# A change to a kernel

A Trainium2 kernel in raw Bass. Each change is traced through the code before it is run; then its result is given, and at the end why.

## The inputs

From the reference program:

~~~python
D_MODEL = 1024
BATCH = 1
SEQ = 1024
DEPTH = 2
DEC_BATCH = 8
DEC_SEQ = 4
PAST_LEN = 2048
PAGE_SIZE = 128
N_EVEN = (DEPTH + 1) // 2
N_ODD = DEPTH // 2
W_CONV = D_MODEL // 2
CONV_WIDTH = 31
N_HEADS = 8
HEAD_DIM = 64
KV_HEADS = 2
GROUP = N_HEADS // KV_HEADS
W_ATTN = N_HEADS * HEAD_DIM
KV_W = 2 * KV_HEADS * HEAD_DIM
CMP_STRIDE = 16
CMP_BLOCK = 2 * CMP_STRIDE
SEL_BLOCK = 64
N_SEL = 16
WINDOW = 512
Q_BLOCK = 128
W_POOL = D_MODEL
POOL_WINDOWS = (2, 4, 8, 16)
N_POOL_GROUPS = 4
POOL_GROUP_W = W_POOL // N_POOL_GROUPS
POOL_MAX = 16
LN_EPS = 1e-5
NEG_INF = -1e30
SEL_FORCE = 1e9
DEEPNORM_ALPHA = (2 * DEPTH) ** 0.25
DEEPNORM_BETA = (8 * DEPTH) ** -0.25
EVEN_SPLITS = (W_CONV, W_CONV, W_CONV, W_ATTN, KV_W, KV_W, KV_W, 3 * N_HEADS, W_ATTN)
E_IN = 3 * W_CONV + 2 * W_ATTN + 3 * KV_W + 3 * N_HEADS
kernel_name = 'hybrid_conv_nsa_pool_decoder_step'
~~~

The reference program's inputs, by name, type and shape:

~~~text
x_prompt: float32 [1, 1024, 1024]
x_sample: float32 [8, 4, 1024]
cache_kv_cmp: float32 [1, 160, 128, 2, 2, 64]
cache_kv_sel: float32 [1, 160, 128, 2, 2, 64]
state_win_kv: float32 [1, 8, 512, 2, 2, 64]
state_conv: float32 [1, 8, 30, 512]
state_pool: float32 [1, 8, 15, 1024]
page_table: int32 [8, 16]
w_in_even: float32 [1, 1024, 3352]
w_cmp: float32 [1, 32, 2, 2, 64]
conv_w: float32 [1, 31, 512]
conv_b: float32 [1, 512]
conv_ln_g: float32 [1, 512]
conv_ln_b: float32 [1, 512]
w_out_even: float32 [1, 1024, 1024]
w_in_odd: float32 [1, 1024, 2048]
w_pool_grp: float32 [1, 4, 256, 256]
pool_scale: float32 [1, 1024]
w_out_odd: float32 [1, 1024, 1024]
ln_g: float32 [2, 1024]
ln_b: float32 [2, 1024]
~~~

## The kernel

This version passes the check below. Parts that the changes do not touch are left out, as marked.

~~~python
from contextlib import ExitStack
import numpy as np
import concourse.bass as bass
from concourse import mybir
F32 = mybir.dt.float32
F32R = mybir.dt.float32r
BF16 = mybir.dt.bfloat16
I32 = mybir.dt.int32
ALU = mybir.AluOpType
ACT = mybir.ActivationFunctionType
AX = mybir.AxisListType.X
P = 128
D = 1024
SEQ = 1024
DB, DS = 8, 4
NSAMP = DB * DS
T = SEQ + NSAMP
CH = T // 3
KT = D // P
NTT = SEQ // P + 1
WC = 512
CW = 31
HD = 64
GROUP = 4
PAST, PAGE = 2048, 128
NPG = PAST // PAGE
CSTR = 16
NCP = SEQ // CSTR - 1
NCS = (PAST + DS) // CSTR - 1
SELB = 64
NBLK = PAST // SELB
NFREE = NBLK - 2
NPICK = 16 - 3
WIN = 512
PMAX = 16
ALPHA = 4.0 ** 0.25
EPS = 1e-5
NEG = -1e30
SCALE = HD ** -0.5
O_VAL, O_GLU, O_AG, O_Q, O_KV, O_G, O_BG = 0, 512, 1024, 1536, 2048, 2816, 2840
E_IN = 3352
UW = CW - 1 + SEQ
US = CW - 1 + DS
VW = PMAX - 1 + SEQ
VS = PMAX - 1 + DS
NM = 26
M_KV, M_Q, M_AG, M_BG = 8, 14, 18, 22
LOW_DVE = (13, 25)
def tok(tt):
    return slice(tt * P, min(tt * P + P, T))
def ntok(tt):
    return min(P, T - tt * P)
def program(nc, x_prompt, x_sample, cache_kv_cmp, cache_kv_sel, state_win_kv, state_conv, state_pool, page_table,
# ... lines 54 to 57 left out
    with ctx:
        ctx.enter_context(nc.allow_non_contiguous_dma("small rows and relayouts"))
        base = (nc.sbuf_base + 31) // 32 * 32
        arena = ctx.enter_context(nc.sbuf_tensor("arena", [P, (206016 + 6368) // 4], F32))
        def at(name, shape, dt, off):
            return nc.alloc_sbuf_tensor_at(name, shape, dt, offset=base + off)
        def sems(*names):
            return [ctx.enter_context(nc.semaphore(n)) for n in names]
        dram = lambda name, shape, dt=F32: nc.dram_tensor(name, shape, dt, kind="Internal").ap()
# ... lines 67 to 69 left out
        PS = ctx.enter_context(nc.psum_tensor("PS", [P, 8, 512], F32))
        XH = at("XH", [P, KT, T], F32R, 0)
        XL = at("XL", [P, KT, T], F32R, 33792)
        XHf, XLf = XH[:].bitcast(F32), XL[:].bitcast(F32)
        Q = at("Q", [P, 4, T], F32, 67584)
        BG = at("BG", [P, 4, T], F32, 84480)
        KV = at("KV", [P, 6, T], F32, 101376)
        U = at("U", [P, 4, UW + DB * US], F32, 126720)
        AG = [at(f"AG{i}", [P, T], F32, o) for i, o in enumerate((126720, 132032, 193632, 197856))]
        Y = at("Y", [P, 4, T], F32, 147936)
        WRAW = at("WRAW", [P, 2, KT, P], F32, 164832)
        WH = at("WH", [P, 2, KT, P], F32R, 173024)
        WL = at("WL", [P, 2, KT, P], F32R, 181216)
        SIG = at("SIG", [P, T], F32, 189408)
        CTMP = at("CTMP", [P, 8, 256], F32, 193632)
        AB = at("AB", [P, 2, 2, 256], F32, 201824)
        WB = at("WB", [P, 32, 256], F32, 67584)
        XC = at("XC", [P, 2, 2048], F32, 147936)
        XIN = at("XIN", [P, 3, D], F32, 101376)
        ROWS = at("ROWS", [34, 512], F32, 101376 + 12288)
        WCR = at("WCR", [32, 256], F32, 101376 + 14336)
        PSR = at("PSR", [8, P], F32, 101376 + 15360)
        STC = at("STC", [120, 2, 512], F32, 101376 + 15872)
        cur = [206528]
        def const(name, shape, dt=F32):
            n = int(np.prod(shape[1:])) * (2 if dt == BF16 else 4)
            t = at(name, shape, dt, cur[0])
            cur[0] += (n + 31) // 32 * 32
            return t
# ... lines 99 to 101 left out
        SM = const("SM", [P, 208])
        ULAST_AT = cur[0]
        ULAST = const("ULAST", [P, 4, 62])
        idxf = const("idxf", [P, 40])
        idx = const("idx", [P, 32], I32)
        GTOK_AT = cur[0]
        GTOK = const("GTOK", [P, NTT, 24])
        KCT = const("KCT", [P, 2, 64])
        STAT = const("STAT", [P, 48])
        EPSC = const("EPSC", [P, 1])
        assert cur[0] <= 206016 + 6368, cur[0]
        VC = at("VC", [64, P], F32, ULAST_AT)
        CWT = SM[:, 0:136].rearrange("p (i k) -> p i k", i=4)
        WCT = SM[:, 136:200].rearrange("p (x j) -> p x j", x=2)
        PSC = SM[:, 200:208]
# ... lines 117 to 128 left out
        (s_dve, s_pool, s_out, s_gd) = sems("s_dve", "s_pool", "s_out", "s_gd")
# ... lines 130 to 135 left out
        UROW = at("UROW", [32, 2, 512], F32, 189408)
        G = at("G", [24, T], F32, 202304)
        SMP = at("SMP", [P, 2, DS, DB], F32, GTOK_AT)
        NSQ = 7
        SQ = at("SQ", [P, NSQ, CH], F32, 136256)
        RSTD = at("RSTD", [P, CH], F32, 136256 + NSQ * CH * 4)
        LN_BANK = ((6, 7, 6), (7, 6, 7))
        TM = at("TM", [P, NTT, 768], F32, 164832)
        def x_rows(tt):
            return xp_rows[tok(tt), :] if tt < NTT - 1 else xs_rows
# ... lines 146 to 165 left out
        def flat(banks):
            return banks.rearrange("p a c -> p (a c)")
        def samples(tile_cols):
            return tile_cols.rearrange("p (b t) -> p b t", b=DB)
# ... lines 170 to 221 left out
        def load_w(sp, m):
            at_col = 0
            for c, n in mm_cols(m):
                sp.dma_start(WRAW[:, m % 2, :, at_col:at_col + n], w_in[:, :, c:c + n]).then_inc(s_raw[m % 2], 16)
                at_col += n
        def low(eng, m):
            n = 24 if m == NM else P
            eng.wait_ge(s_wh, m + 1)
            eng.tensor_tensor(WL[:, m % 2, :, 0:n], WRAW[:, m % 2, :, 0:n], WH[:, m % 2, :, 0:n].bitcast(F32),
                              ALU.subtract).then_inc(s_wl, 1)
        def pool_program(po):
            k = [0]
            def link(ins):
                k[0] += 1
                ins.then_inc(s_pool, 1)
                po.wait_ge(s_pool, k[0])
# ... lines 238 to 247 left out
            def gather(n):
                b, hf = n // 2, n % 2
                if n >= 2:
                    po.wait_ge(s_xcfree, n - 1)
                o = 8 + 8 * hf + b
                po.indirect_dma_start(out=XC[:, n % 2, :], out_offset=None, in_=cmp_halves,
                                      in_offset=bass.IndirectOffsetOnAxis(ap=idx[:, o:o + 1], axis=0))\
                    .then_inc(s_xc[n % 2], 16)
# ... lines 256 to 281 left out
            def high(m):
                act.wait_ge(s_raw[m % 2], raw_need[m])
                if m >= 2:
                    act.wait_ge(s_mm, m - 1)
                n = 24 if m == NM else P
                act.activation(WH[:, m % 2, :, 0:n], WRAW[:, m % 2, :, 0:n], ACT.Copy).then_inc(s_wh, 1)
# ... lines 288 to 324 left out
            def square(n):
                c, i = n // 4, n % 4
                act.wait_ge(s_yc, c + 1)
                if n >= NSQ:
                    act.wait_ge(s_sqr, n - NSQ + 1)
                act.activation(SQ[:, n % NSQ, :], Y[:, i, c * CH:c * CH + CH], ACT.Square).then_inc(s_sq, 1)
            def deviation(c):
                act.wait_ge(s_sqr, 4 * c + 4)
                if c:
                    act.wait_ge(s_yn, 4 * c)
                act.activation(RSTD[:, :], PS[:, LN_BANK[1][c], 0:CH], ACT.Sqrt, bias=EPSC[:, :]).then_inc(s_stdc, 1)
# ... lines 336 to 367 left out
            def link(ins):
                k[0] += 1
                ins.then_inc(s_dve, 1)
                v.wait_ge(s_dve, k[0])
# ... lines 372 to 398 left out
            def glu(i):
                v.wait_ge(s_ev, 2 + 2 * i + 2)
                v.tensor_tensor(U[:, i, CW - 1:UW], U[:, i, CW - 1:UW], SIG[:, 0:SEQ], ALU.mult)
                us = samples(U[:, i, UW:])[:, :, CW - 1:US]
                link(v.tensor_tensor(us, us, SIG[:, SEQ:T].rearrange("p (b t) -> p b t", b=DB), ALU.mult))
                v.tensor_copy(ULAST[:, i, 0:CW - 1], U[:, i, SEQ:UW])
                v.tensor_copy(ULAST[:, i, CW - 1:].rearrange("p (b t) -> p b t", b=DB), us).then_inc(s_u, 1)
# ... lines 406 to 528 left out
            def product(slot, mcols):
                b0 = 3 * slot
                for kk in range(KT):
                    for n, (w, x) in enumerate(((WH, XH), (WH, XL), (WL, XH))):
                        for c in range(3):
                            ins = pe.matmul(PS[0:mcols, b0 + c, 0:CH], w[:, slot, kk, 0:mcols], x[:, kk, c * CH:(c + 1) * CH],
                                            start=(kk == 0 and n == 0), stop=(kk == KT - 1 and n == 2))
                return ins
            def mean(c):
                if c == 2:
                    pe.wait_ge(s_yc, 1)
                for i in range(4):
                    ins = pe.matmul(PS[:, LN_BANK[0][c], 0:CH], meanm[:, :], Y[:, i, c * CH:(c + 1) * CH], start=(i == 0),
                                    stop=(i == 3))
                ins.then_inc(s_mean, 1)
            def variance(c):
                if c == 0:
                    pe.wait_ge(s_yc, 2)
                elif c == 1:
                    pe.wait_ge(s_yc, 3)
                else:
                    pe.wait_ge(s_stdc, 1)
                for i in range(4):
                    pe.wait_ge(s_sq, 4 * c + i + 1)
                    pe.matmul(PS[:, LN_BANK[1][c], 0:CH], meanm[:, :], SQ[:, (4 * c + i) % NSQ, :], start=(i == 0),
                              stop=(i == 3)).then_inc(s_sqr, 1)
            def one(m):
                pe.wait_ge(s_wl, m + 1)
                pe.wait_ge(s_ev, m + 1)
                product(m % 2, 24 if m == NM else P).then_inc(s_mm, 1)
# ... lines 559 to 599 left out
        PRS = at("PRS", [P, GROUP, SEQ], F32, 16896)
        PRW = at("PRW", [P, GROUP, WIN + P], F32, 50688)
        PRC = at("PRC", [P, GROUP, 64], F32, 60928)
        PT = at("PT", [P, 2, 512], F32, 61952)
        MASKC = at("MASKC", [P, SEQ], BF16, 200800)
        MASKW = at("MASKW", [P, WIN + P], BF16, 202848)
        NMX, DEN, RCP = (STAT[:, 12 * i:12 * i + 12] for i in range(3))
        CMPB, SELBR, WINB = 0, 1, 2
        UNITS = [(qt, gp, br) for qt in range(SEQ // P) for gp in range(2) for br in (SELBR, WINB, CMPB)]
        NP = 2 * len(UNITS)
        NO = 2 * (SEQ // P)
        QBD = at("QBD", [P, DB, 32], F32, 122496)
        SE = at("SE", [P, 64], F32, 124320)
        GR = SE[:, 0:6].rearrange("p (a c) -> p a c", a=2)
        TCOL = SE[:, 6:7]
# ... lines 615 to 617 left out
        EMX, ENM, EDN, ERC = (SE[:, 27 + 4 * i:31 + 4 * i] for i in range(4))
        TI = at("TI", [P, 8], I32, 124320 + 256)
        NEWM = at("NEWM", [P, 2, NSAMP], F32, 124608)
        PTN = at("PTN", [NSAMP, 2, 64], F32, 124864)
        LOW = at("LOW", [P, 8], F32, 125376)
        GSM = at("GSM", [P, P], F32, 125408)
        KCA = at("KCA", [P, DB, 256], F32, 101376)
        KCB = [at("KCB0", [P, 4, 256], F32, 192480), at("KCB1", [P, 4, 256], F32, 196576)]
        KCTS = at("KCTS", [P, 4, 2, P], F32, 159488)
        LT = at("LT", [P, NFREE, NFREE], F32, 114048)
        RG = at("RG", [P, NFREE, NFREE], F32, 192480)
        RE = at("RE", [P, NFREE, NFREE], F32, 196096)
        RING = at("RING", [P, 2, 4096], F32, 126720)
        KTS = at("KTS", [P, 2, 512], F32, 114048)
        SS = at("SS", [P, PAST + NSAMP], F32, 192480)
        SW = at("SW", [P, WIN + NSAMP], F32, 204128)
        PTS = at("PTS", [P, 16, 64], F32, 159488)
        PTW = at("PTW", [P, 4, 64], F32, 163584)
        M128, PC, PTC, OS = (TM[:, 2 * i:2 * i + 2, 512:640] for i in range(4))
        M32, CNT, SCR = (TM[:, 2 * i:2 * i + 2, 256:288] for i in range(3))
        def window(b):
            return TM[:, 4 * (b % 2):4 * (b % 2) + 4, 0:256]
        (s_qbd, s_kab, s_gr, s_wc0, s_wc1, s_kc, s_cnm, s_cex, s_pcn, s_pcg, s_rank, s_snm, s_eex, s_ern, s_esc, s_pvb, s_lt,
         s_gsm2, s_xf, s_xe) = sems(
            "s_qbd", "s_kab", "s_gr", "s_wc0", "s_wc1", "s_kc", "s_cnm", "s_cex", "s_pcn", "s_pcg", "s_rank", "s_snm", "s_eex",
            "s_ern", "s_esc", "s_pvb", "s_lt", "s_gsm2", "s_xf", "s_xe")
        s_wc = [s_wc0, s_wc1]
        s_ring = sems("s_ring0", "s_ring1")
        def key_tiles(u):
            qt, _, br = UNITS[u]
            return {SELBR: list(range(qt + 1)), WINB: list(range(max(0, qt - 4), qt + 1)), CMPB: [0]}[br]
        def nkeys(u):
            return NCP if UNITS[u][2] == CMPB else P * len(key_tiles(u))
        def banks_each(u):
            return -(-nkeys(u) // 512)
        def probs(u, x, k0, n):
            return {SELBR: PRS, WINB: PRW, CMPB: PRC}[UNITS[u][2]][:, x, k0:k0 + n]
        def mask_of(u):
            qt, _, br = UNITS[u]
            n = nkeys(u)
            if br == CMPB:
                return mask_cmp[:, 56 - 8 * qt:56 - 8 * qt + NCP]
            if br == WINB and qt >= 4:
                return MASKW[:, :]
            return MASKC[:, SEQ - n:SEQ]
        PV_PARTS = 4
        SAMPLE = [(("kca",), 12000, 0)]
        for a in range(2):
            SAMPLE += [(("kct", a), 2500, 600), (("take", ("kct", a)), 700, 0)]
        SAMPLE += [(("csc",), 1300, 1600), (("cmax",), 900, 0), (("cexp",), 1200, 0), (("cnorm",), 1200, 0),
                   (("gs",), 1300, 600), (("take", ("gs",)), 700, 0),
                   (("pct",), 1500, 300), (("take", ("pct",)), 500, 0)]
        SAMPLE += [(("rank", a, n), 2500, 0) for a in range(2) for n in range(3)]
        for gi in range(4):
            for i in range(5):
                for b in (2 * gi, 2 * gi + 1):
                    first = i == 0 and b == 2 * gi
                    SAMPLE += [(("kt", b, i), (24000 if gi else 2500) if first else 1300, 600), (("take", ("kt", b, i)), 700, 0)]
                SAMPLE += [(("sc", gi, i), 1300, 700), (("take", ("sc", gi, i)), 700, 0)]
            SAMPLE += [(("new", gi), 1300, 500), (("take", ("new", gi)), 500, 0),
                       (("low", gi), 900, 0), (("sexp", gi), 800, 0), (("srec", gi), 3000, 0), (("sscale", gi), 400, 0)]
            for i in range(3):
                SAMPLE += [(("pt", gi, i), 1300 if i else 4000, 700), (("take", ("pt", gi, i)), 700, 0)]
            SAMPLE += [(("pv", gi, k), 0 if k else 1300, 1600) for k in range(PV_PARTS)]
            if gi < 3:
                SAMPLE.append((("gather", gi + 1), 0, 0))
            SAMPLE.append((("take", ("pv", gi, PV_PARTS - 1)), 700, 0))
            if gi % 2:
                SAMPLE += [(("ot", gi // 2), 1300, 300), (("take", ("ot", gi // 2)), 500, 0)]
        BANK7 = [x[1] for x, _, _ in SAMPLE if x[0] == "take"]
        BANK7.insert(2, ("csc",))
        filled = {x: n + 1 for n, x in enumerate(BANK7)}
        def emptied(x):
            if x == ("csc",):
                return s_cex, 2
            return s_xe, filled[x] - (filled[x] > filled[("csc",)])
        ORDER = []
        turn_unit, unit_last_turn, scores_end = [], {}, {}
        todo = [(u, i) for u in range(len(UNITS)) for i in range(len(key_tiles(u)))]
        at_ns, pair, since, later, to_exp, to_rcp, scaled = 0, 0, 0, [], [], [], -1
        nxt_sample, sample_at = 0, SAMPLE[0][1]
        LAG = 5000
        while pair < NP or todo or nxt_sample < len(SAMPLE):
            if pair == NP and not todo:
                at_ns = max(at_ns, sample_at)
            while nxt_sample < len(SAMPLE) and sample_at <= at_ns:
                x, _, cost = SAMPLE[nxt_sample]
                ORDER.append(x)
                at_ns += cost
                nxt_sample += 1
                if nxt_sample < len(SAMPLE):
                    sample_at = at_ns + SAMPLE[nxt_sample][1]
            if pair == NP and not todo:
                ORDER += later
                later = []
                continue
            u, i = todo[0] if todo else (len(UNITS), 0)
# ... lines 715 to 717 left out
            if ready and (since < 2 or not slot_free):
                ORDER.append(("T", len(turn_unit), u, i))
                turn_unit.append(u)
                unit_last_turn[u] = len(turn_unit) - 1
                todo.pop(0)
# ... lines 723 to 725 left out
            else:
                ORDER.append(("S", pair))
                at_ns += nkeys(pair // 2) * 2 + 150
                if pair % 2:
                    scores_end[pair // 2] = at_ns
                to_exp = [pair]
                pair += 1
                since = 0
                turned_branch = False
            ORDER += [("E", p) for p in exp_now] + [("C", p) for p in rcp_now]
            scaled = max([scaled] + rcp_now)
            if pair == NP and to_exp:
                ORDER += [("C", p) for p in to_rcp] + [("E", NP - 1), ("C", NP - 1)]
                scaled, to_exp, to_rcp = NP - 1, [], []
            ORDER += later
            later = [("O", u // 3)] if turned_branch else []
            if pair == NP and not todo:
                ORDER.append(("F",))
        NB = 4
        row_bank, row_waits, holder, nxt = [], [], {}, 0
        for j in range(2 * NP):
            n = banks_each(j // 4)
            nxt = (nxt + n - 1) // n * n % NB
            row_waits.append(max(holder.get(nxt + i, -1) for i in range(n)))
            row_bank.append(nxt)
            for i in range(n):
                holder[nxt + i] = j
            nxt = (nxt + n) % NB
        def scores_of(p, h):
            u, b0 = p // 2, row_bank[2 * p + h]
            return flat(PS[:, b0:b0 + banks_each(u), :])[:, 0:nkeys(u)]
        def stat(p, h):
            return 2 * (p % 6) + h
        def evac_count(t):
            return (s_pted, t // 2 + 1) if t % 2 == 0 else (s_ptea, t // 2 + 1)
        def rows_of(b):
            return slice(32 * (b % 4), 32 * (b % 4) + 32)
        def grp_rows(gi):
            return slice(64 * (gi % 2), 64 * (gi % 2) + 64)
        def pe_attention(pe):
            pending = [None]
            def values(t, u, i):
                qt, gp, br = UNITS[u]
                pe.wait_ge(*evac_count(t))
                first = br == SELBR and i == 0
                n = 2 * qt + gp
                if first and n:
                    pe.wait_ge(s_om, n)
                kt = key_tiles(u)[i]
                for h in range(2):
                    hb = HD * h
                    v, rows = {SELBR: (TM[:, kt, 384 + hb:384 + hb + HD], P), WINB: (TM[:, kt, 640 + hb:640 + hb + HD], P),
                               CMPB: (VC[0:NCP, hb:hb + HD], NCP)}[br]
                    ins = pe.matmul(PS[hb:hb + HD, 6, 256 * gp:256 * gp + 256], v, PT[0:rows, t % 2, 256 * h:256 * h + 256],
                                    start=first, stop=(br == CMPB))
                ins.then_inc(s_pv, 1)
            def flush():
                if pending[0]:
                    values(*pending[0])
                pending[0] = None
            def bank7_free(x):
                if filled[x] > 1:
                    pe.wait_ge(*emptied(BANK7[filled[x] - 2]))
            def sample(x):
                if x[0] == "kct":
                    bank7_free(x)
                    pe.wait_ge(s_kc, x[1] + 1)
                    for j in range(4):
                        ins = pe.transpose(PS[:, 7, j * P:j * P + NCS], KCA[0:NCS, 4 * x[1] + j, 0:P], ident[0:NCS, 0:NCS])
                    ins.then_inc(s_xf, 1)
                elif x[0] == "csc":
                    bank7_free(x)
                    pe.wait_ge(s_qbd, 1)
                    for b in range(DB):
                        ins = pe.matmul(PS[rows_of(b), 7, b // 4 * P:b // 4 * P + NCS], QBD[:, b, :], KCTS[:, b % 4, b // 4, 0:NCS],
                                        start=True, stop=True)
                    ins.then_inc(s_xf, 1)
                elif x[0] == "gs":
                    bank7_free(x)
                    pe.wait_ge(s_gsm2, 1)
# ... lines 806 to 808 left out
                    ins.then_inc(s_xf, 1)
                elif x[0] == "pct":
                    bank7_free(x)
                    pe.wait_ge(s_pcg, 2)
                    for a in range(2):
                        ins = pe.transpose(PS[:, 7, a * P:a * P + P], PC[:, a, :], ident[:, :])
                    ins.then_inc(s_xf, 1)
                elif x[0] == "kt":
                    _, b, i = x
                    bank7_free(x)
# ... lines 819 to 825 left out
                    ins.then_inc(s_xf, 1)
                elif x[0] == "sc":
                    bank7_free(x)
                    for b in (2 * x[1], 2 * x[1] + 1):
                        ins = pe.matmul(PS[rows_of(b), 7, :], QBD[:, b, :], KTS[:, b % 2, :], start=True, stop=True)
                    ins.then_inc(s_xf, 1)
                elif x[0] == "new":
                    bank7_free(x)
                    for n, keys in enumerate((KV[:, 2, SEQ:T], KV[:, 4, SEQ:T])):
                        for b in (2 * x[1], 2 * x[1] + 1):
                            ins = pe.matmul(PS[rows_of(b), 7, n * NSAMP:n * NSAMP + NSAMP], QBD[:, b, :], keys, start=True, stop=True)
                    ins.then_inc(s_xf, 1)
                elif x[0] == "pt":
                    _, gi, i = x
                    r = grp_rows(gi)
# ... lines 841 to 850 left out
                    ins.then_inc(s_xf, 1)
                elif x[0] == "pv":
                    _, gi, part = x
                    if part == 0:
                        bank7_free(("pv", gi, PV_PARTS - 1))
                    terms = []
                    for n in range(23):
                        for b in (2 * gi, 2 * gi + 1):
# ... lines 859 to 866 left out
                            else:
                                p, w = PTC[0:NCS, b // 4, rows_of(b)], KCA[0:NCS, b, P:256]
                            terms.append((n, b, p, w))
                    for n, b, p, w in terms[12 * part:12 * part + 12]:
                        ins = pe.matmul(PS[rows_of(b), 7, 0:P], p, w, start=(n == 0), stop=(n == 22))
                    if part == PV_PARTS - 1:
                        ins.then_inc(s_pvb, 1)
                elif x[0] == "ot":
                    bank7_free(x)
                    pe.transpose(PS[:, 7, 0:P], OS[:, x[1], :], ident[:, :]).then_inc(s_xf, 1)
            pe.wait_ge(s_stdc, 3)
            pe.wait_ge(s_gtok, 1)
            pe.wait_ge(s_tm, NTT)
            for ev in ORDER:
                if ev[0] == "S":
                    p = ev[1]
# ... lines 883 to 915 left out
        def evacuate_turn(eng, copy, t, u, sem):
            eng.wait_ge(s_tpt, t + 1)
            if t >= 2:
                eng.wait_ge(s_pv, t - 1)
            rows = NCP if UNITS[u][2] == CMPB else P
            copy(PT[0:rows, t % 2, :], PS[0:rows, 4 + t % 2, :]).then_inc(sem, 1)
        def act_attention(act):
            copy = lambda o, i: act.activation(o, i, ACT.Copy)
            act.wait_ge(s_al, 4)
            def exponential(p):
                u = p // 2
                if u >= 3:
                    act.wait_ge(s_tpt, unit_last_turn[u - 3] + 1)
                for h in range(2):
                    c = stat(p, h)
                    act.wait_ge(s_nm, 2 * p + h + 1)
                    act.activation(probs(u, 2 * (p % 2) + h, 0, nkeys(u)), scores_of(p, h), ACT.Exp, bias=NMX[:, c:c + 1],
                                   scale=-1.0, accum_out=DEN[:, c:c + 1]).then_inc(s_exp, 1)
            def sample(x):
                if x[0] == "cexp":
                    act.wait_ge(s_stored, 1)
                    for a in range(2):
                        act.wait_ge(s_cnm, a + 1)
                        act.activation(PC[:, a, 0:NCS], PS[:, 7, a * P:a * P + NCS], ACT.Exp, bias=ENM[:, a:a + 1], scale=SCALE,
                                       accum_out=EDN[:, a:a + 1]).then_inc(s_cex, 1)
                elif x[0] == "sexp":
                    gi = x[1]
                    r = grp_rows(gi)
                    act.wait_ge(s_snm, gi + 1)
                    for i, t in enumerate((SS, SW)):
                        act.activation(t[r, :], t[r, :], ACT.Exp, bias=ENM[r, 2 + i:3 + i], scale=-1.0,
                                       accum_out=EDN[r, 2 + i:3 + i]).then_inc(s_eex, 1)
                elif x[0] == "take" and x[1][0] in ("kct", "pct", "kt", "pt"):
                    x = x[1]
                    act.wait_ge(s_xf, filled[x] - len([y for y in BANK7[:filled[x]] if y[0] == "pv"]))
                    if x[0] == "kct":
                        ins = copy(KCTS[:, :, x[1], 0:NCS], PS[:, 7, :].rearrange("p (b n) -> p b n", b=4)[:, :, 0:NCS])
                    elif x[0] == "pct":
                        ins = copy(PTC[:, :, :], PS[:, 7, 0:2 * P].rearrange("p (a r) -> p a r", a=2))
                    elif x[0] == "kt":
                        act.wait_ge(s_rank, 2)
                        ins = copy(KTS[:, x[1] % 2, :], PS[:, 7, :])
                    elif x[2] < 2:
                        ins = copy(PTS[:, 8 * x[2]:8 * x[2] + 8, :], PS[:, 7, :].rearrange("p (j r) -> p j r", j=8))
                    else:
                        copy(PTW[:, :, :], PS[:, 7, 0:256].rearrange("p (j r) -> p j r", j=4))
                        ins = copy(PTN[:, :, :], PS[0:NSAMP, 7, 256:384].rearrange("p (j r) -> p j r", j=2))
                    ins.then_inc(s_xe, 1)
            for ev in ORDER:
                if ev[0] == "E":
                    exponential(ev[1])
# ... lines 967 to 971 left out
        def dve_attention(v, link):
            def recip(p):
                c = stat(p, 0)
                d = DEN[:, c:c + 2]
                v.wait_ge(s_exp, 2 * p + 2)
                if UNITS[p // 2][2] == CMPB:
                    link(v.tensor_scalar(d, d, 1e-30, None, ALU.max))
                v.reciprocal(RCP[:, c:c + 2], d).then_inc(s_rc, 1)
            def lowest(out, in0, mask, acc):
                return v.tensor_tensor_reduce(out=out, in0=in0, in1=mask, scale=-SCALE, scalar=1e27, op0=ALU.add, op1=ALU.min,
                                              accum_out=acc)
            def sample(x):
                if x[0] == "kca":
                    v.wait_ge(s_kab, 16 * 5)
                    for a in range(2):
                        k = KCA[0:NCS, 4 * a:4 * a + 4, :]
                        v.tensor_tensor(k, k, KCB[a][0:NCS, :, :], ALU.add).then_inc(s_kc, 1)
                    v.wait_ge(s_kc, 2)
                elif x[0] == "cmax":
                    v.wait_ge(s_stored, 1)
                    v.memset(PC[:, :, NCS:P], 0.0)
                    v.wait_ge(s_xf, filled[("csc",)])
                    for a in range(2):
                        link(v.tensor_reduce(EMX[:, a:a + 1], PS[:, 7, a * P:a * P + NCS], AX, ALU.max))
                        v.tensor_scalar(ENM[:, a:a + 1], EMX[:, a:a + 1], -SCALE, None, ALU.mult).then_inc(s_cnm, 1)
                elif x[0] == "cnorm":
                    for a in range(2):
                        v.wait_ge(s_cex, a + 1)
                        link(v.reciprocal(ERC[:, a:a + 1], EDN[:, a:a + 1]))
                        v.tensor_scalar(PC[:, a, 0:NCS], PC[:, a, 0:NCS], ERC[:, a:a + 1], None, ALU.mult).then_inc(s_pcn, 1)
                elif x == ("take", ("gs",)):
                    v.wait_ge(s_gr, 32)
                    link(v.memset(M32[:, :, :], 0.0))
                    v.wait_ge(s_xf, filled[("gs",)])
                    for a in range(2):
                        ins = v.tensor_reduce(SCR[:, a, :], PS[:, 7, a * P:a * P + P].rearrange("p (k e) -> p k e", e=4)[:, :, 0:3],
                                              AX, ALU.add)
                    ins.then_inc(s_xe, 1)
                    for a in range(2):
                        v.tensor_scalar(PC[:, a, :], PC[:, a, :], GR[:, a, 0:1], None, ALU.mult).then_inc(s_pcg, 1)
                    v.wait_ge(s_pcg, 2)
                elif x[0] == "rank":
                    _, a, n = x
                    me = SCR[:, a, 1:1 + NFREE].unsqueeze(2).to_broadcast([P, NFREE, NFREE])
# ... lines 1016 to 1023 left out
                    else:
                        link(v.tensor_reduce(CNT[:, a, 0:NFREE], RG[:, :, :], AX, ALU.add))
                        link(v.tensor_scalar(M32[:, a, 1:1 + NFREE], CNT[:, a, 0:NFREE], NPICK - 0.5, NEG, ALU.is_gt, ALU.mult))
                        v.tensor_copy(M128[:, a, :].rearrange("p (k e) -> p k e", e=4),
                                      M32[:, a, :].unsqueeze(2).to_broadcast([P, NBLK, 4])).then_inc(s_rank, 1)
                        v.wait_ge(s_rank, a + 1)
                elif x[0] == "low":
                    gi = x[1]
                    r = grp_rows(gi)
                    v.wait_ge(*emptied(("new", gi)))
                    v.tensor_reduce(ENM[r, 2:3], LOW[r, 0:5], AX, ALU.min)
                    v.tensor_reduce(ENM[r, 3:4], LOW[r, 5:7], AX, ALU.min).then_inc(s_snm, 1)
                elif x[0] == "srec":
                    r = grp_rows(x[1])
                    v.wait_ge(s_eex, 2 * x[1] + 2)
                    v.reciprocal(ERC[r, 2:4], EDN[r, 2:4]).then_inc(s_ern, 1)
                elif x[0] == "take" and x[1][0] in ("sc", "new", "pv", "ot"):
                    x = x[1]
                    gi = x[1]
                    r, a = grp_rows(gi), gi // 2
                    if x[0] == "pv":
                        v.wait_ge(s_pvb, gi + 1)
                        v.tensor_copy(OS[r, a, :], PS[r, 7, 0:P]).then_inc(s_xe, 1)
                        return
                    v.wait_ge(s_xf, filled[x] - len([y for y in BANK7[:filled[x]] if y[0] == "pv"]))
                    if x[0] == "sc" and x[2] < 4:
                        i = x[2]
                        lowest(SS[r, i * 512:i * 512 + 512].rearrange("p (j n) -> p j n", j=4),
                               PS[r, 7, :].rearrange("p (j n) -> p j n", j=4),
                               M128[r, a, :].unsqueeze(1).to_broadcast([64, 4, P]), LOW[r, i:i + 1]).then_inc(s_xe, 1)
                    elif x[0] == "sc":
                        oldest = PS[r, 7, :].rearrange("p (k n) -> p k n", k=4)[:, :, 0]
                        link(v.tensor_tensor(oldest, oldest, WM4[r, :], ALU.add))
                        lowest(SW[r, 0:WIN], PS[r, 7, :], MASKC[r, 0:WIN], LOW[r, 5:6]).then_inc(s_xe, 1)
                    elif x[0] == "new":
                        lowest(SS[r, PAST:], PS[r, 7, 0:NSAMP], NEWM[r, a, :], LOW[r, 4:5])
                        lowest(SW[r, WIN:], PS[r, 7, NSAMP:2 * NSAMP], NEWM[r, a, :], LOW[r, 6:7]).then_inc(s_xe, 1)
# ... lines 1061 to 1068 left out
            v.wait_ge(s_masks, 1)
            for ev in ORDER:
                if ev[0] == "S":
                    p = ev[1]
# ... lines 1073 to 1093 left out
        def pool_attention(po, link):
            def gather(b):
                po.indirect_dma_start(out=RING[:, b % 2, :], out_offset=None, in_=sel_chunks,
                                      in_offset=bass.IndirectOffsetOnAxis(ap=idx[:, 24 + b:25 + b], axis=0))\
                    .then_inc(s_ring[b % 2], 16)
# ... lines 1099 to 1112 left out
            scaled_pairs = 0
            for ev in ORDER:
                if ev[0] == "C":
                    scaled_pairs += 1
# ... lines 1117 to 1120 left out
                    for h in range(2):
                        c = (GROUP * h + 2 * gp + p % 2) * 3 + br
                        x = probs(u, 2 * (p % 2) + h, 0, nkeys(u))
                        po.tensor_scalar(x, x, RCP[:, stat(p, h):stat(p, h) + 1], GTOK[:, qt, c:c + 1], ALU.mult, ALU.mult)\
                            .then_inc(s_scl, 1)
                elif ev[0] == "sscale":
                    gi = ev[1]
                    r, a = grp_rows(gi), gi // 2
# ... lines 1129 to 1152 left out
        def dve_sample_early(v, link):
# ... lines 1154 to 1165 left out
            new = NEWM[:, :, :].rearrange("p a (b t) -> p (a b) t", t=DS)
            v.tensor_tensor(new, new, NM4.unsqueeze(1).to_broadcast([P, 2 * DB, DS]), ALU.add).then_inc(s_qbd, 1)
            v.wait_ge(s_qbd, 1)
        (s_iota,) = sems("s_iota")
# ... lines 1170 to 1189 left out
        def act_join(act):
            act.wait_ge(s_sc, 2 * NP)
            act_out_weights(act, 0, range(4))
            act.wait_ge(s_done_attn, 1)
            for tt in range(NTT):
                act.activation(XH[:, 4:8, tok(tt)], BG[:, :, tok(tt)], ACT.Copy).then_inc(s_oh, 1)
            act.wait_ge(s_ol, NTT)
            act_out_weights(act, 0, range(4, KT))
        def dve_join(v):
            def low(tt):
                v.wait_ge(s_oh, tt + 1)
                v.tensor_tensor(XL[:, 4:8, tok(tt)], BG[:, :, tok(tt)], XHf[:, 4:8, tok(tt)], ALU.subtract).then_inc(s_ol, 1)
            dve_out_weight(v, 1)
            low(0)
            dve_out_weight(v, 3)
            for tt in range(1, NTT):
                low(tt)
            dve_out_weight(v, 5)
            dve_out_weight(v, 7)
        WOH = at("WOH", [P, KT, D], F32R, 67584)
        WOL = at("WOL", [P, KT, D], F32R, 101376)
        WOR = [at("WOR0", [P, 4, D], F32, 134144), at("WOR1", [P, 4, D], F32, 139520)]
        XR = [at("XR0", [P, 2, D], F32, 150528), at("XR1", [P, 2, D], F32, 155904)]
        R = [at("R0", [P, 3, D], F32, 134144), at("R1", [P, 3, D], F32, 139520)]
        GB = at("GB", [P, 2, D], F32, 189408)
        BST = at("BST", [P, 2, 16], F32, 197600)
        names = ("wor0", "wor1", "wor2", "wor3", "woh", "wol", "wod", "gb", "xr0", "xr1", "y", "res", "var", "std", "nrm", "aff", "xt",
                 "xh", "xl", "st0", "st1", "st2", "rq")
        OUT = dict(zip(names, sems(*[f"s_o_{n}" for n in names])))
        LEFT = dict(wor0=48, wor1=48, wor2=48, wor3=48, woh=KT, wol=KT // 2, gb=32, xr0=16 * 5, xr1=16 * 4, y=NTT, res=NTT, var=NTT, std=NTT,
                    nrm=NTT, aff=NTT, xt=0, xh=0, xl=0, st0=48, st1=48, st2=48, rq=NTT)
        def wait_out(eng, layer, name, value):
            eng.wait_ge(OUT[name], value + (LEFT[name] if layer else 0))
        def wait_wol(eng, layer, kk):
            if layer:
                wait_out(eng, 1, "wol", kk + 1)
            else:
                eng.wait_ge(OUT[("wol", "wod")[kk % 2]], kk // 2 + 1)
        x1_rows = lambda tt: x1_dram[tok(tt), :]
        y_rows = lambda tt: y_prompt[0][tok(tt), :] if tt < NTT - 1 else y_sample.rearrange("b t d -> (b t) d")
        RES_IN = (x_rows, x1_rows)
        RES_OUT = (x1_rows, y_rows)
        W_OUT = (w_out_even[0], w_out_odd[0])
# ... lines 1233 to 1251 left out
        def sp_out_tiles(sp, layer):
            s = OUT
            for tt in range(NTT):
                n = ntok(tt)
                if tt + 2 < NTT:
                    wait_out(sp, layer, "res", tt + 1)
                    sp.dma_start(XR[layer][0:ntok(tt + 2), tt % 2, :], RES_IN[layer](tt + 2)).then_inc(s[f"xr{tt % 2}"], 16)
                wait_out(sp, layer, "aff", tt + 1)
                sp.dma_start(RES_OUT[layer](tt), R[layer][0:n, tt % 3, :]).then_inc(s[f"st{tt % 3}"], 16)
        def sp_out_end(sp, layer):
            for i in range(3):
                wait_out(sp, layer, f"st{i}", 16 * (NTT // 3))
        def act_out_weights(act, layer, kks=range(KT)):
            s = OUT
            for kk in kks:
                extra = kk // 4 if layer == 0 else 0
                wait_out(act, layer, f"wor{kk % 4}", 16 * (kk // 4 + 1 + extra))
                act.activation(WOH[:, kk, :], WOR[layer][:, kk % 4, :], ACT.Copy).then_inc(s["woh"], 1)
        def dve_out_weight(v, kk):
            wait_out(v, 0, "woh", kk + 1)
            v.tensor_tensor(WOL[:, kk, :], WOR[0][:, kk % 4, :], WOH[:, kk, :].bitcast(F32), ALU.subtract).then_inc(OUT["wod"], 1)
        def pool_out_weights(po, layer):
            s = OUT
            for kk in (range(KT) if layer else range(0, KT, 2)):
                wait_out(po, layer, "woh", kk + 1)
                if layer and kk:
                    po.wait_ge(s_ml, kk)
                po.tensor_tensor(WOL[:, kk, :], WOR[layer][:, kk % 4, :], WOH[:, kk, :].bitcast(F32), ALU.subtract)\
                    .then_inc(s["wol"], 1)
        def pe_out(pe, layer):
            s = OUT
            def turn(tt):
                n = ntok(tt)
                wait_out(pe, layer, "aff", tt + 1)
                if tt >= 2:
                    wait_out(pe, layer, "xl", 2 * (tt - 1))
                for hf in range(2):
                    for j in range(4):
                        ins = pe.transpose(PS[:, 4 + 2 * (tt % 2) + hf, j * P:j * P + n],
                                           R[layer][0:n, tt % 3, (4 * hf + j) * P:(4 * hf + j + 1) * P], ident[0:n, 0:n])
                    ins.then_inc(s["xt"], 1)
# ... lines 1293 to 1311 left out
        def dve_out(v, link, layer):
            s = OUT
            def low(tt):
                n = ntok(tt)
                for hf in range(2):
                    wait_out(v, layer, "xh", 2 * tt + hf + 1)
                    v.tensor_tensor(XL[:, 4 * hf:4 * hf + 4, tok(tt)],
                                    PS[:, 4 + 2 * (tt % 2) + hf, :].rearrange("p (k t) -> p k t", k=4)[:, :, 0:n],
                                    XHf[:, 4 * hf:4 * hf + 4, tok(tt)], ALU.subtract).then_inc(s["xl"], 1)
            for tt in range(NTT):
# ... lines 1322 to 1334 left out
                link(v.bn_aggr(st[:, 12:14], st[:, 0:12].rearrange("p (a c) -> p a c", a=2)))
                v.tensor_scalar(st[:, 14:15], st[:, 13:14], EPS, None, ALU.add).then_inc(s["var"], 1)
                if layer == 0 and tt >= 3:
                    low(tt - 3)
# ... lines 1339 to 1346 left out
            def high(tt):
                n = ntok(tt)
                for hf in range(2):
                    wait_out(act, layer, "xt", 2 * tt + hf + 1)
                    act.activation(XH[:, 4 * hf:4 * hf + 4, tok(tt)],
                                   PS[:, 4 + 2 * (tt % 2) + hf, :].rearrange("p (k t) -> p k t", k=4)[:, :, 0:n],
                                   ACT.Copy).then_inc(s["xh"], 1)
# ... lines 1354 to 1362 left out
        def pool_out(po, layer):
            s = OUT
            wait_out(po, layer, "gb", 32)
            for tt in range(NTT):
                r = R[layer][0:ntok(tt), tt % 3, :]
                wait_out(po, layer, "nrm", tt + 1)
                po.tensor_tensor(r, r, GB[0:ntok(tt), 0, :], ALU.mult).then_inc(s["rq"], 1)
                wait_out(po, layer, "rq", tt + 1)
                po.tensor_tensor(r, r, GB[0:ntok(tt), 1, :], ALU.add).then_inc(s["aff"], 1)
        V = at("V", [P, KT, VW + DB * VS], F32, 67584)
        GT = at("GT", [P, KT, T], F32, 105696)
        SA = at("SA", [P, VW + DB * VS], F32, 139488)
        SB = at("SB", [P, VW + DB * VS], F32, 144256)
        GRAW = at("GRAW", [P, 8, 256], F32, 149056)
        VLAST = at("VLAST", [P, KT, 47], F32, 157248)
        STP = at("STP", [120, D], F32, 197728)
        VROW = at("VROW", [NSAMP, 2, D], F32, 197728)
        GH = at("GH", [P, 8, 256], F32R, 173024)
        GL = at("GL", [P, 8, 256], F32R, 181216)
        RT = at("RT", [P, 16], F32, 158784)
        RTI = at("RTI", [P, 16], F32, 158848)
# ... lines 1384 to 1390 left out
        def load_w2(sp, m):
            sp.dma_start(WRAW[:, m % 2, :, :], w_in2[:, :, m * P:m * P + P]).then_inc(s_raw2[m % 2], 16)
# ... lines 1393 to 1454 left out
            def high(m):
                act.wait_ge(s_raw2[m % 2], 16 * (m // 2 + 1))
                if m >= 2:
                    act.wait_ge(s_mm2, m - 1)
                act.activation(WH[:, m % 2, :, :], WRAW[:, m % 2, :, :], ACT.Copy).then_inc(s_wh2, 1)
# ... lines 1460 to 1491 left out
        def pool_mixer_weights(po):
            for m in range(2):
                po.wait_ge(s_wh2, m + 1)
                po.tensor_tensor(WL[:, m, :, :], WRAW[:, m, :, :], WH[:, m, :, :].bitcast(F32), ALU.subtract).then_inc(s_wl2, 1)
            pool_out(po, 0)
            for m in range(2, NM2):
                po.wait_ge(s_wh2, m + 1)
                po.tensor_tensor(WL[:, m % 2, :, :], WRAW[:, m % 2, :, :], WH[:, m % 2, :, :].bitcast(F32),
                                 ALU.subtract).then_inc(s_wl2, 1)
            po.wait_ge(s_gh, 1)
            po.tensor_tensor(GL[:, :, :], GRAW[:, :, :], GH[:, :, :].bitcast(F32), ALU.subtract).then_inc(s_gl, 1)
# ... lines 1503 to 1561 left out
        def sp_late(sp):
            sp_sample(sp)
            sp.wait_ge(s_pvb, DB // 2)
            sp_out_loads(sp, 0)
            sp_mixer(sp)
            sp_out_end(sp, 0)
            sp.wait_ge(s_d, KT)
            sp.wait_ge(s_gl, 1)
            sp_out_loads(sp, 1)
            sp_out_tiles(sp, 1)
            sp_out_end(sp, 1)
        (s_done_attn,) = sems("s_done_attn")
        def pool_late(po, link):
            pool_sample_early(po, link)
            pool_attention(po, link)
            pool_out_weights(po, 0)
            pool_mixer_weights(po)
            pool_out_weights(po, 1)
            pool_out(po, 1)
        def act_late(act):
            act_attention(act)
            act_join(act)
            act_mixer(act)
            act_out(act, 1)
        def dve_late(v, link):
            dve_sample_early(v, link)
            dve_attention(v, link)
            dve_join(v)
            dve_out(v, link, 0)
            dve_mixer(v, link)
            dve_out(v, link, 1)
        def pe_late(pe):
            pe_attention(pe)
            pe.wait_ge(s_done_attn, 1)
            pe_out(pe, 0)
            pe_mixer(pe)
            pe.wait_ge(s_ml, KT)
            pe_out(pe, 1)
        block = ctx.enter_context(nc.Block())
        @block.sync
        def _(sp):
            sp_program(sp)
        @block.gpsimd
        def _(po):
            pool_program(po)
        @block.scalar
        def _(act):
            act_program(act)
        @block.vector
        def _(v):
            dve_program(v)
        @block.tensor
        def _(pe):
            pe_program(pe)
_INS = ['x_prompt', 'x_sample', 'cache_kv_cmp', 'cache_kv_sel', 'state_win_kv', 'state_conv', 'state_pool', 'page_table',
        'w_in_even', 'w_cmp', 'conv_w', 'conv_b', 'conv_ln_g', 'conv_ln_b', 'w_out_even', 'w_in_odd', 'w_pool_grp',
        'pool_scale', 'w_out_odd', 'ln_g', 'ln_b']
_OUTS = [(1, SEQ, D), (DB, DS, D),
         (1, 1, SEQ, 2, 2, HD), (1, 1, SEQ, 2, 2, HD), (1, 1, WIN, 2, 2, HD), (1, 1, CW - 1, WC), (1, 1, PMAX - 1, D),
         (1, DB, DS, 2, 2, HD), (1, DB, DS, 2, 2, HD), (1, DB, WIN, 2, 2, HD), (1, DB, CW - 1, WC), (1, DB, PMAX - 1, D)]
def kernel(**inputs):
# ... lines 1623 to 1626 left out
    for name in _INS:
        a = np.ascontiguousarray(inputs[name])
        arrays["in_" + name] = a
        args.append(nc.dram_tensor("in_" + name, a.shape, mybir.dt.from_np(a.dtype), kind="ExternalInput").ap())
    for i, shape in enumerate(_OUTS):
        args.append(nc.dram_tensor(f"out_{i}", shape, F32, kind="ExternalOutput").ap())
# ... lines 1633 to 1636 left out
~~~

## The check

Each version is built for the chip and then run in the instruction-level simulator with its race detector on. The run must end, and the outputs must be finite and agree with the reference within bounds. A version can fail by a data race, a semaphore race, a deadlock, NaN or inf, wrong values, a read of memory that it has not written, or a refusal by the build. The simulator fills memory that was never written with NaN and refuses most reads of bytes that still belong to an earlier tile.

## Change 1, to the kernel above

~~~diff
--- before.py
+++ after.py
@@ -663,27 +663,26 @@
         PV_PARTS = 4
         SAMPLE = [(("kca",), 12000, 0)]
         for a in range(2):
-            SAMPLE += [(("kct", a), 2500, 600), (("take", ("kct", a)), 700, 0)]
-        SAMPLE += [(("csc",), 1300, 1600), (("cmax",), 900, 0), (("cexp",), 1200, 0), (("cnorm",), 1200, 0),
-                   (("gs",), 1300, 600), (("take", ("gs",)), 700, 0),
-                   (("pct",), 1500, 300), (("take", ("pct",)), 500, 0)]
-        SAMPLE += [(("rank", a, n), 2500, 0) for a in range(2) for n in range(3)]
+            SAMPLE += [(("kct", a), 1000 if a else 2000, 600), (("take", ("kct", a)), 0, 0)]
+        SAMPLE += [(("csc",), 1000, 1600), (("cmax",), 0, 0), (("cexp",), 0, 0), (("cnorm",), 0, 0),
+                   (("gs",), 4000, 600), (("take", ("gs",)), 0, 0), (("pct",), 1500, 300), (("take", ("pct",)), 0, 0)]
+        SAMPLE += [(("rank", a, n), 2000, 0) for a in range(2) for n in range(3)]
         for gi in range(4):
             for i in range(5):
                 for b in (2 * gi, 2 * gi + 1):
                     first = i == 0 and b == 2 * gi
-                    SAMPLE += [(("kt", b, i), (24000 if gi else 2500) if first else 1300, 600), (("take", ("kt", b, i)), 700, 0)]
-                SAMPLE += [(("sc", gi, i), 1300, 700), (("take", ("sc", gi, i)), 700, 0)]
-            SAMPLE += [(("new", gi), 1300, 500), (("take", ("new", gi)), 500, 0),
-                       (("low", gi), 900, 0), (("sexp", gi), 800, 0), (("srec", gi), 3000, 0), (("sscale", gi), 400, 0)]
+                    SAMPLE += [(("kt", b, i), (16000 if gi else 2000) if first else 1000, 600), (("take", ("kt", b, i)), 0, 0)]
+                SAMPLE += [(("sc", gi, i), 1000, 700), (("take", ("sc", gi, i)), 0, 0)]
+            SAMPLE += [(("new", gi), 1000, 500), (("take", ("new", gi)), 0, 0),
+                       (("low", gi), 0, 0), (("sexp", gi), 500, 0), (("srec", gi), 2500, 0), (("sscale", gi), 0, 0)]
             for i in range(3):
-                SAMPLE += [(("pt", gi, i), 1300 if i else 4000, 700), (("take", ("pt", gi, i)), 700, 0)]
-            SAMPLE += [(("pv", gi, k), 0 if k else 1300, 1600) for k in range(PV_PARTS)]
+                SAMPLE += [(("pt", gi, i), 1000 if i else 2500, 700), (("take", ("pt", gi, i)), 0, 0)]
+            SAMPLE += [(("pv", gi, k), 100 if k else 1000, 1600) for k in range(PV_PARTS)]
             if gi < 3:
                 SAMPLE.append((("gather", gi + 1), 0, 0))
-            SAMPLE.append((("take", ("pv", gi, PV_PARTS - 1)), 700, 0))
+            SAMPLE.append((("take", ("pv", gi, PV_PARTS - 1)), 0, 0))
             if gi % 2:
-                SAMPLE += [(("ot", gi // 2), 1300, 300), (("take", ("ot", gi // 2)), 500, 0)]
+                SAMPLE += [(("ot", gi // 2), 1000, 300), (("take", ("ot", gi // 2)), 0, 0)]
         BANK7 = [x[1] for x, _, _ in SAMPLE if x[0] == "take"]
         BANK7.insert(2, ("csc",))
         filled = {x: n + 1 for n, x in enumerate(BANK7)}
~~~

### Trace

1. The diff has one hunk. It alters only the second element of the `SAMPLE` tuples: the delay before an event.
 - `kct`, `csc`, `gs`, `rank`: delays change, and each `take`, `cmax`, `cexp` and `cnorm` goes to delay 0.
 - `kt`, `sc`, `new`, `low`, `sexp`, `srec`, `sscale`, `pt`, the first `pv` part, `ot`: shorter delays (the later `pv` parts go from 0 to 100); the first `kt` of groups 1 to 3 goes from 24000 to 16000.
 - No address, semaphore, bank or shape is edited. The tuple names and their list order must be compared, since `BANK7` and `filled` come from them.

2. List order. The old sequence is kca, kct0, take, kct1, take, csc, cmax, cexp, cnorm, gs, take, pct, take, six ranks. The new one is the same. In each group, ten kt with takes and five sc with takes, then new, low, sexp, srec, sscale, three pt, four pv, gather for gi<3, take pv, ot for odd gi. All are unchanged. `BANK7.insert(2, ("csc",))` still lands after the two kct takes, so filled[kct0]=1, kct1=2, csc=3, gs=4, pct=5.

3. Semaphore values at those places. `emptied(csc)` is `s_cex, 2`. For gs, `emptied` gives s_xe 4-1=3: takes kct0, kct1, gs make three increments. For pct it is 4. The first kt has filled 6 and waits `s_xe` >= 4. These values do not depend on delays.

4. Does a take with delay 0 read bank 7 too early? The take on ACT has `act.wait_ge(s_xf, filled[x] - ...)`. For kct1 that is 2, reached by the second `ins.then_inc(s_xf, 1)` on the last transpose. The Trainium skill's PSUM page says an increment attached to the producing matmul fires on completion. Matmuls start and complete in program order, so the last one covers the group. The delay never supplied this order.

5. Does the next fill overwrite an unread bank 7? `bank7_free(x)` waits for `emptied(BANK7[filled[x] - 2])`. For gs that is `s_cex >= 2`, after both cexp reads. `cmax` reads bank 7 on DVE as well: cexp waits `s_cnm >= a + 1`, whose increment follows the linked reduction. The two halves: cexp a=0 reads the bank while DVE may reduce a=1. That is the same pair of instructions with the same semaphores as before, and only the distance between them could alter: between cmax and cexp on DVE the order is cmax a=0, then a=1, with ACT free to run at s_cnm=1. Could a bank conflict arise there? Both are reads by ACT and DVE of bank 7, and the chip page warns that such reads collide. The old 1200 ns delay moved the ACT event behind other ACT work, without any wait. Under the new order, cexp a=0 may come sooner. A real overlap is thus possible in both versions. Whether the detector counts read against read is not shown, so this stays a small residual risk.

6. Group 0 kt: `KTS` shares 114048 with `LT`. The ACT take has `act.wait_ge(s_rank, 2)`, and the last rank increments it, so the shorter rank delays are covered. For KTS slot b%2, the take of kt(0,1) follows a PE transpose that waited for the sc(0,0) take, and the sc matmuls ended before their `s_xf`. That closes the slot.

7. Group reuse. For PTS, group 1's pt take overwrites what group 0's pv matmuls read. PE fills kt of group 1 only after `emptied(("pv",0,3))`, and DVE's pv take waits `s_pvb >= 1`. The 16000 delay before group 1 is for the gathers: kt's ring wait is in the left-out lines 819 to 825, and pool's wait at gather in 1129 to 1152. Neither is edited, and the delay could never have stood in for them on an engine.

8. Does the new interleaving make a cycle? PE, Activation, DVE and Pool walk the one `ORDER`. Sample waits point to earlier samples: take after fill, sexp after low, srec after sexp, sscale after srec. The printed attention waits point to the same event or to earlier ones. A single list whose dependencies point back cannot deadlock. The `slot_free` and `ready` lines (715 to 717) are left out; they depend on `at_ns`, but the printed exponential wait, `unit_last_turn[u - 3] + 1`, is built from the resulting list.

9. The builder loop's end. `later` holds the last `("O", 15)` after the last T. It is appended only in `if pair == NP and not todo: ORDER += later`, which needs another trip, and the loop goes on only while `nxt_sample < len(SAMPLE)`. Do samples still outlast attention? If not, O for unit group 15 is dropped.
 - New delays: before the groups 12000+2000+1000+1000+4000+1500+12000 = 33500. Per group without the first kt: 9000+5000+1000+3000+4500+1300 = 23800, so 95200 in four; first kts 2000+48000; ot 2000. Total 180700.
 - Old: 42000 + 185200 + 74500 + 3600 = 305300.
 - Attention scores: 35808 keys*2 + 96*150 = 86016. Turns: 2*(36+30+8) = 148 at a cost in lines 723 to 725, left out.
 - Both clocks advance together during sample costs, so delays are compared with attention costs. Each nonzero new delay (about 114 of them) also rounds up to the end of an attention step, adding perhaps 50000 to 80000.
 So samples need about 230000 to 260000. They outlast attention if a turn costs below about 1000 to 1150. The unseen cost decides it.

10. Correction to step 8: the list is complete only under step 9's condition. If O were missing, the last attention output would not be combined, and depending on hidden counts the kernel would hang or give wrong values. Nothing printed shows this happening.

11. Weighing. The riskiest spot is the end of the schedule loop, open because the turn cost is not printed. The early bank 7 reads are closed by `s_xf`, `s_cnm` and `emptied`. The remaining change moves ready work closer together under unchanged waits. The forecast is that the version passes, with a lost last `O` and a resulting hang as the main alternative.

Verdict before the run: it passes the check (chance of passing: 66 in 100).

### Result

The version failed with a data race.

~~~text
PsumBankConflict: PSUM bank conflict (core 0): Activation READ(PS) and the earlier DVE READ(PS) both use PSUM bank 7, partitions 0-31, and nothing orders them: the earlier instruction is DVE instruction #523 and engine Activation is only synchronized with DVE instructions through #522.
Prior Instruction I-3490 : DVE TensorReduce out=[dt.float32@SE_98_set+28:[[64, 128], [1, 1]]] in=[dt.float32@PS_set+3712:[[4096, 128], [1, 127]]] op=AluOpType.max axis=AxisListType.X  update:S[s_dve]++1
Current Instruction I-1481 : ACT Activation wait:S[s_cnm]>=1 out=[dt.float32@TM_90_set+2048:[[6912, 128], [1, 127]], dt.float32@SE_98_set+35:[[64, 128], [1, 1]]] in=[dt.float32@PS_set+3584:[[4096, 128], [1, 127]], dt.float32@SE_98_set+31:[[64, 128], [1, 1]], 0.125, 0] func=ActivationFunctionType.Exp  update:S[s_cex]++1
~~~

## Trying a fix

Step 5 named this pair as a residual risk. Activation I-1481 is `cexp` for `a=0`, released by `s_cnm>=1`; DVE #523, I-3490, is `cmax` reducing `a=1`. Both read bank 7, and `s_cnm` reaches 1 before #523. Activation must wait for both reductions, hence `s_cnm>=2`.

~~~diff
--- before.py
+++ after.py
@@ -935,5 +935,5 @@
                     act.wait_ge(s_stored, 1)
                     for a in range(2):
-                        act.wait_ge(s_cnm, a + 1)
+                        act.wait_ge(s_cnm, 2)
                         act.activation(PC[:, a, 0:NCS], PS[:, 7, a * P:a * P + NCS], ACT.Exp, bias=ENM[:, a:a + 1], scale=SCALE,
                                        accum_out=EDN[:, a:a + 1]).then_inc(s_cex, 1)
~~~

The second `s_cnm` increment follows both linked reductions, so neither exponential can overlap a DVE read of bank 7, and the `gs` fill still waits for `s_cex` 2. `cmax` never waits for `cexp`, so no cycle is added and all counts stay. What remains is a fault hidden behind this one, above all the last `O` event of step 9 if the shorter sample schedule ends before attention. That keeps the forecast below certainty. Chance of passing: 84 in 100.

The patched version deadlocked.

~~~text
DeadlockException: Deadlock detected!
simulate(): machine quiescent with 18 timeline(s) still parked — deadlock:
  core 0 I-2251: parked on SemWait { wait: SyncWait { sync_type: semaphore, id: 238, ant_name: Some("s_done_attn"), wait_mode: sem_ge_imm, wait_value: Some(1), wait_reg: None }, receive_overhead_ns: 8 }
  core 0 I-2252: parked on DeviceAcquire { device: Engine { engine: Activation, component: WAIT_STAGE }, role: OTHER, parts: DeviceParts { mask: 65535, mode: 0 } }
  core 0 I-2253: parked on DeviceAcquire { device: Engine { engine: Activation, component: WAIT_STAGE }, role: OTHER, parts: DeviceParts { mask: 65535, mode: 0 } }
  core 0 I-2254: parked on DeviceAcquire { device: Engine { engine: Activation, component: WAIT_STAGE }, role: OTHER, parts: DeviceParts { mask: 65535, mode: 0 } }
[cut]
~~~

### A second try, on top of the first

The race is gone, and a deadlock that it hid shows: Activation's I-2251 waits for `s_done_attn` 1. The message is cut, so DVE's and PE's waits are missing. `act_join` first passed `s_sc` at `2 * NP`, so the scores were scaled and the end is what hangs. Step 9 gives the likely cause. The trip with the last T sets `later = [("O", u // 3)]`, 47 // 3 = 15, and appends F. `later` reaches `ORDER` only on another trip, which `nxt_sample < len(SAMPLE)` alone used to grant. Printed delays fell from 305300 to 180700, so the samples likely ran out first and O 15 was lost. A repair can grant a trip while `later` is not empty. The loop condition supplies it whichever side ends last, and keeps the new delays.

~~~diff
--- before.py
+++ after.py
@@ -697,5 +697,5 @@
         nxt_sample, sample_at = 0, SAMPLE[0][1]
         LAG = 5000
-        while pair < NP or todo or nxt_sample < len(SAMPLE):
+        while pair < NP or todo or nxt_sample < len(SAMPLE) or later:
             if pair == NP and not todo:
                 at_ns = max(at_ns, sample_at)
~~~

The extra trip appends O 15 after F, clears `later` and continues, so the builder loop ends and F is not appended twice. If samples remain, the order is unchanged. The tail now runs after the last sample, so output loads released by `s_pvb` may overlap the last attention work; the printed addresses of `WOR0`, `XR0` and `GB` miss what it reads. The left-out consumer of O and a further hidden fault remain the risks, and a pass is likelier. Chance of passing: 80 in 100.

The patched version passed the check.

The runs confirm both edits in turn: the wait for `s_cnm` 2 removed the race, and `or later` the deadlock. That O 15 was lost rested on left-out lines; the pass bears it out. "so the scores were scaled" does not follow: `act_join` waits for `s_sc`, while scaling increments `s_scl`. The version, not run on a chip, cures both faults and gives up the first exponential's overlap with the second reduction and its scaling.

## Why change 1 failed

The rule for the race is in the message and in the Trainium skill's PSUM page: two engines may not access one bank and quadrant together, two reads at disjoint columns included. On a chip an overlap raises `PSUM_COLLISION` and mostly returns wrong data to the colliding readers. This pair there: not run.

The unsafe wait also stands in the passing kernel. There the 1200 delay before `cexp` likely let attention events into `ORDER` after `cmax`, and an `act.wait_ge(s_nm, ...)` of an `E` event likely carried ACT past the second reduction. With `cmax` costing 0 and a delay of 0, `cexp` directly follows it.

The rule for the deadlock: events that a builder loop holds back for its next trip must still reach the list, by another trip or after the loop. Before the change, samples still left after the last turn kept the loop going, so the last `O` was appended.

The trace in hindsight. Step 5 reached the exact pair, "cexp a=0 reads the bank while DVE may reduce a=1", and recalled that such reads collide. It then left it as "a small residual risk" because "Whether the detector counts read against read is not shown". Given the cited rule on bank conflicts, the missing order should have been the finding.

Its claims that the old delay moved the ACT event "behind other ACT work, without any wait" and that "A real overlap is thus possible in both versions" missed that an `E` event carries `act.wait_ge(s_nm, ...)`, and that such waits can order ACT behind the second reduction. Step 11 then called the reads closed by `s_cnm`, against step 5: value 1 precedes the second reduction.

Steps 9 and 10 found the second fault and named a hang as its outcome. The deadlock, and its end in the patched version once the loop also runs for `later`, bear them out. Step 9's totals 180700, 305300, 86016 and 148 recount correctly, but its estimate of 230000 to 260000 could not settle which side ended last. The missing guard on `later` was printed, so a loop whose completeness hung on an unseen cost deserved more weight than step 11's "main alternative".

To carry over. When a change to schedule numbers removes events between a producer and a consumer on another engine, recheck each semaphore value against every access to the same PSUM bank and quadrant still to come, reads against reads included, because waits in the removed events may have supplied the order. Check too that the loop that builds the schedule cannot end in a way that drops events it still holds back.
